# Mixer B attention scores: rotated queries and keys kept as single fp32 tiles in place of high/low fp32r pairs, with the matching semaphores and Pool work

A Trainium2 kernel in raw Bass, reviewed for correctness before it was run.

## The reference

~~~python
import math
import jax, jax.numpy as jnp
from jax import lax
import numpy as np
D_MODEL = 1024
BATCH = 1
SEQ = 1024
DEPTH = 2
DEC_BATCH = 8
DEC_SEQ = 1
PAST_LEN = 4096
PAGE_SIZE = 128
HEAD_DIM = 64
ROT_DIM = HEAD_DIM // 4
ROPE_THETA = 500000.0
DILATED_GROUPS = ((128, 1), (512, 4), (2048, 16))
N_GROUPS_A = len(DILATED_GROUPS)
N_HEADS_A = D_MODEL // HEAD_DIM
N_HEADS_B = D_MODEL // HEAD_DIM
N_KV_HEADS_B = 2
GQA_B = N_HEADS_B // N_KV_HEADS_B
WINDOW_B = 128
BLOCK_B = 128
D_FF = 2816
CONV_W = 3
N_MIXERS = 2
N_LAYERS_A = (DEPTH + 1) // 2
N_LAYERS_B = DEPTH // 2
ALPHA = (2.0 * DEPTH) ** 0.25
BETA = (8.0 * DEPTH) ** -0.25
LN_EPS = 1e-5
NEG_INF = -1e30
SCALE = 1.0 / math.sqrt(HEAD_DIM)
kernel_name = "hybrid_dilated_swa_sink_convffn_step"
def rope(x, pos):
    half = ROT_DIM // 2
    inv_freq = ROPE_THETA ** (-jnp.arange(half, dtype=jnp.float32) * 2.0 / ROT_DIM)
    ang = pos.astype(jnp.float32)[:, None] * inv_freq[None, :]
    ang = ang.reshape((ang.shape[0],) + (1,) * (x.ndim - 3) + (half,))
    cos, sin = jnp.cos(ang), jnp.sin(ang)
    x1, x2, rest = x[..., :half], x[..., half:ROT_DIM], x[..., ROT_DIM:]
    return jnp.concatenate([(x1 * cos - x2 * sin).astype(x.dtype),
                            (x2 * cos + x1 * sin).astype(x.dtype), rest], axis=-1)
def layer_norm(x, g, b):
    xf = x.astype(jnp.float32)
    mu = xf.mean(-1, keepdims=True)
    var = jnp.square(xf - mu).mean(-1, keepdims=True)
    return ((xf - mu) * lax.rsqrt(var + LN_EPS) * g + b).astype(x.dtype)
def band_pair(xb):
    prev = jnp.concatenate([jnp.zeros_like(xb[:, :1]), xb[:, :-1]], axis=1)
    return jnp.concatenate([prev, xb], axis=2)
def masked_softmax_lse(s, mask):
    s = jnp.where(mask, s, NEG_INF)
    m = s.max(axis=-1, keepdims=True)
    e = jnp.exp(s - m)
    den = e.sum(axis=-1, keepdims=True)
    return e / den, (m + jnp.log(den))[..., 0]
def sink_softmax(s, mask, sinks):
    sink = sinks.astype(jnp.float32).reshape((1, N_KV_HEADS_B, GQA_B) + (1,) * (s.ndim - 3))
    s = jnp.where(mask, s, NEG_INF)
    m = jnp.maximum(s.max(axis=-1, keepdims=True), sink)
    e = jnp.exp(s - m)
    return e / (e.sum(axis=-1, keepdims=True) + jnp.exp(sink - m))
def merge_by_denominator(outs, lses):
    o = jnp.stack(outs)
    w = jax.nn.softmax(jnp.stack(lses), axis=0)
    return jnp.sum(w[..., None] * o, axis=0)
def a_project(x, pos, w_qkv):
    B, T, _ = x.shape
    qkv = (x @ w_qkv).reshape(B, T, N_GROUPS_A, 3, N_HEADS_A, HEAD_DIM)
    return rope(qkv[:, :, :, 0], pos), rope(qkv[:, :, :, 1], pos), qkv[:, :, :, 2]
def dilated_band_attention(q, k, v, win, dil):
    B, S, H, Dh = q.shape
    band = win // dil
    L = S // dil
    nb = -(-L // band)
    Lp = nb * band
    def to_classes(t):
        t = t.reshape(B, L, dil, H, Dh).transpose(0, 2, 1, 3, 4).reshape(B * dil, L, H, Dh)
        return jnp.pad(t, ((0, 0), (0, Lp - L), (0, 0), (0, 0))).reshape(B * dil, nb, band, H, Dh)
    qb = to_classes(q)
    kk = band_pair(to_classes(k))
    vv = band_pair(to_classes(v))
    s = jnp.einsum('nbqhd,nbphd->nhbqp', qb, kk).astype(jnp.float32) * SCALE
    i = jnp.arange(band)[:, None]
    p = jnp.arange(2 * band)[None, :]
    dist = band + i - p
    blk = jnp.arange(nb)[:, None, None]
    mask = (dist >= 0) & (dist <= band) & ((blk > 0) | (p >= band))
    probs, lse = masked_softmax_lse(s, mask)
    o = jnp.einsum('nhbqp,nbphd->nbqhd', probs, vv)
    o = o.reshape(B, dil, Lp, H, Dh)[:, :, :L].transpose(0, 2, 1, 3, 4).reshape(B, S, H, Dh)
    lse = lse.transpose(0, 2, 3, 1).reshape(B, dil, Lp, H)[:, :, :L].transpose(0, 2, 1, 3).reshape(B, S, H)
    return o, lse
def mixer_a_prompt(x, pos, w_qkv, w_o):
    B, S, _ = x.shape
    q, k, v = a_project(x, pos, w_qkv)
    outs, lses, states = [], [], []
    for g, (win, dil) in enumerate(DILATED_GROUPS):
        o, lse = dilated_band_attention(q[:, :, g], k[:, :, g], v[:, :, g], win, dil)
        outs.append(o)
        lses.append(lse)
        keep = min(win, S)
        states.append(jnp.stack([k[:, S - keep:, g], v[:, S - keep:, g]], axis=1))
    y = merge_by_denominator(outs, lses).astype(x.dtype).reshape(B, S, N_HEADS_A * HEAD_DIM) @ w_o
    return y, states
def mixer_a_sample(x, pos, bufs, w_qkv, w_o):
    B, T, _ = x.shape
    q, k, v = a_project(x, pos, w_qkv)
    outs, lses, states = [], [], []
    for g, (win, dil) in enumerate(DILATED_GROUPS):
        buf = bufs[g]
        L = buf.shape[2]
        new_st = jnp.concatenate([buf[:, :, T:], jnp.stack([k[:, :, g], v[:, :, g]], axis=1)], axis=2)
        idx = L + jnp.arange(T)[:, None] - dil * jnp.arange(win // dil + 1)[None, :]
        valid = idx >= 0
        in_head = (idx < T)[None, None, :, :, None, None]
        g_head = buf[:, :, jnp.clip(idx, 0, T - 1)]
        g_tail = new_st[:, :, jnp.clip(idx - T, 0, L - 1)]
        kvg = jnp.where(in_head, g_head, g_tail)
        s = jnp.einsum('bthd,btkhd->bhtk', q[:, :, g], kvg[:, 0]).astype(jnp.float32) * SCALE
        probs, lse = masked_softmax_lse(s, valid[None, None])
        outs.append(jnp.einsum('bhtk,btkhd->bthd', probs, kvg[:, 1]))
        lses.append(lse.transpose(0, 2, 1))
        states.append(new_st)
    y = merge_by_denominator(outs, lses).astype(x.dtype).reshape(B, T, N_HEADS_A * HEAD_DIM) @ w_o
    return y, states
def b_project(x, pos, w_qkv, b_qkv):
    B, T, _ = x.shape
    qkv = x @ w_qkv + b_qkv
    nq = N_HEADS_B * HEAD_DIM
    nkv = N_KV_HEADS_B * HEAD_DIM
    q = rope(qkv[..., :nq].reshape(B, T, N_KV_HEADS_B, GQA_B, HEAD_DIM), pos)
    k = rope(qkv[..., nq:nq + nkv].reshape(B, T, N_KV_HEADS_B, HEAD_DIM), pos)
    v = qkv[..., nq + nkv:].reshape(B, T, N_KV_HEADS_B, HEAD_DIM)
    return q, k, v
def mixer_b_prompt(x, pos, w_qkv, b_qkv, sinks, w_o, b_o):
    B, S, _ = x.shape
    q, k, v = b_project(x, pos, w_qkv, b_qkv)
    nb = S // BLOCK_B
    qb = q.reshape(B, nb, BLOCK_B, N_KV_HEADS_B, GQA_B, HEAD_DIM)
    kk = band_pair(k.reshape(B, nb, BLOCK_B, N_KV_HEADS_B, HEAD_DIM))
    vv = band_pair(v.reshape(B, nb, BLOCK_B, N_KV_HEADS_B, HEAD_DIM))
    s = jnp.einsum('bnqhgd,bnphd->bhgnqp', qb, kk).astype(jnp.float32) * SCALE
    i = jnp.arange(BLOCK_B)[:, None]
    p = jnp.arange(2 * BLOCK_B)[None, :]
    dist = BLOCK_B + i - p
    blk = jnp.arange(nb)[:, None, None]
    mask = (dist >= 0) & (dist < WINDOW_B) & ((blk > 0) | (p >= BLOCK_B))
    probs = sink_softmax(s, mask, sinks)
    o = jnp.einsum('bhgnqp,bnphd->bnqhgd', probs, vv).astype(x.dtype).reshape(B, S, N_HEADS_B * HEAD_DIM)
    keep = min(WINDOW_B, S)
    return o @ w_o + b_o, jnp.stack([k[:, S - keep:], v[:, S - keep:]], axis=1)
def mixer_b_sample(x, pos, buf, w_qkv, b_qkv, sinks, w_o, b_o):
    B, T, _ = x.shape
    q, k, v = b_project(x, pos, w_qkv, b_qkv)
    L = buf.shape[2]
    kf = jnp.concatenate([buf[:, 0], k], axis=1)
    vf = jnp.concatenate([buf[:, 1], v], axis=1)
    s = jnp.einsum('bthgd,brhd->bhgtr', q, kf).astype(jnp.float32) * SCALE
    dist = L + jnp.arange(T)[:, None] - jnp.arange(L + T)[None, :]
    mask = (dist >= 0) & (dist < WINDOW_B)
    probs = sink_softmax(s, mask, sinks)
    o = jnp.einsum('bhgtr,brhd->bthgd', probs, vf).astype(x.dtype).reshape(B, T, N_HEADS_B * HEAD_DIM)
    return o @ w_o + b_o, jnp.stack([kf[:, T:], vf[:, T:]], axis=1)
def conv_ffn(x, prev, w_up, conv_w, conv_b, w_down):
    T = x.shape[1]
    gu = x @ w_up
    g, u = gu[..., :D_FF], gu[..., D_FF:]
    gfull = jnp.concatenate([prev.astype(g.dtype), g], axis=1)
    gc = conv_b + sum(conv_w[j] * gfull[:, j:j + T] for j in range(CONV_W))
    return (jax.nn.silu(gc) * u) @ w_down, gfull[:, T:]
def setup_inputs(seed: int = 0) -> dict:
    key = jax.random.key(seed)
    ks = jax.random.split(key, 24)
    f32 = jnp.float32
    def nrm(k, shape, scale):
        return jax.random.normal(k, shape, f32) * scale
    x_prompt = nrm(ks[0], (BATCH, SEQ, D_MODEL), 1.0)
    x_sample = nrm(ks[1], (DEC_BATCH, DEC_SEQ, D_MODEL), 1.0)
    cache_a1 = nrm(ks[2], (N_LAYERS_A, DEC_BATCH, 2, min(DILATED_GROUPS[0][0], PAST_LEN), N_HEADS_A, HEAD_DIM), 1.0)
    cache_a2 = nrm(ks[3], (N_LAYERS_A, DEC_BATCH, 2, min(DILATED_GROUPS[1][0], PAST_LEN), N_HEADS_A, HEAD_DIM), 1.0)
    cache_a3 = nrm(ks[4], (N_LAYERS_A, DEC_BATCH, 2, min(DILATED_GROUPS[2][0], PAST_LEN), N_HEADS_A, HEAD_DIM), 1.0)
    cache_b = nrm(ks[5], (N_LAYERS_B, DEC_BATCH, 2, min(WINDOW_B, PAST_LEN), N_KV_HEADS_B, HEAD_DIM), 1.0)
    state_ffn = nrm(ks[6], (DEPTH, DEC_BATCH, CONV_W - 1, D_FF), 1.0)
    wa = nrm(ks[7], (N_LAYERS_A, D_MODEL, N_GROUPS_A, 3, N_HEADS_A * HEAD_DIM), D_MODEL ** -0.5)
    w_qkv_a = (wa * jnp.array([1.0, 1.0, BETA], f32)[:, None]).reshape(N_LAYERS_A, D_MODEL, -1)
    w_o_a = nrm(ks[8], (N_LAYERS_A, N_HEADS_A * HEAD_DIM, D_MODEL), (N_HEADS_A * HEAD_DIM) ** -0.5 * BETA)
    col_scale_b = jnp.concatenate([jnp.ones(((N_HEADS_B + N_KV_HEADS_B) * HEAD_DIM,), f32),
                                   jnp.full((N_KV_HEADS_B * HEAD_DIM,), BETA, f32)])
    w_qkv_b = nrm(ks[9], (N_LAYERS_B, D_MODEL, (N_HEADS_B + 2 * N_KV_HEADS_B) * HEAD_DIM), D_MODEL ** -0.5) * col_scale_b
    b_qkv_b = nrm(ks[10], (N_LAYERS_B, (N_HEADS_B + 2 * N_KV_HEADS_B) * HEAD_DIM), 0.02)
    sinks_b = nrm(ks[11], (N_LAYERS_B, N_HEADS_B), 0.5)
    w_o_b = nrm(ks[12], (N_LAYERS_B, N_HEADS_B * HEAD_DIM, D_MODEL), (N_HEADS_B * HEAD_DIM) ** -0.5 * BETA)
    b_o_b = nrm(ks[13], (N_LAYERS_B, D_MODEL), 0.02)
    w_up = nrm(ks[14], (DEPTH, D_MODEL, 2 * D_FF), D_MODEL ** -0.5)
    conv_w = nrm(ks[15], (DEPTH, CONV_W, D_FF), 0.5)
    conv_b = nrm(ks[16], (DEPTH, D_FF), 0.02)
    w_down = nrm(ks[17], (DEPTH, D_FF, D_MODEL), D_FF ** -0.5 * BETA)
    ln_g = 1.0 + nrm(ks[18], (DEPTH, 2, D_MODEL), 0.02)
    ln_b = nrm(ks[19], (DEPTH, 2, D_MODEL), 0.02)
    return {"x_prompt": x_prompt, "x_sample": x_sample,
            "cache_a1": cache_a1, "cache_a2": cache_a2, "cache_a3": cache_a3,
            "cache_b": cache_b, "state_ffn": state_ffn,
            "w_qkv_a": w_qkv_a, "w_o_a": w_o_a,
            "w_qkv_b": w_qkv_b, "b_qkv_b": b_qkv_b, "sinks_b": sinks_b, "w_o_b": w_o_b, "b_o_b": b_o_b,
            "w_up": w_up, "conv_w": conv_w, "conv_b": conv_b, "w_down": w_down,
            "ln_g": ln_g, "ln_b": ln_b}
def reference(x_prompt, x_sample, cache_a1, cache_a2, cache_a3, cache_b, state_ffn,
              w_qkv_a, w_o_a, w_qkv_b, b_qkv_b, sinks_b, w_o_b, b_o_b,
              w_up, conv_w, conv_b, w_down, ln_g, ln_b):
    caches_a = (cache_a1, cache_a2, cache_a3)
    pos_p = jnp.arange(x_prompt.shape[1], dtype=jnp.int32)
    pos_s = PAST_LEN + jnp.arange(x_sample.shape[1], dtype=jnp.int32)
    xp, xs = x_prompt, x_sample
    new_a_p = [[] for _ in range(N_GROUPS_A)]
    new_a_s = [[] for _ in range(N_GROUPS_A)]
    new_b_p, new_b_s, new_f_p, new_f_s = [], [], [], []
    for i in range(DEPTH):
        j = i // N_MIXERS
        if i % N_MIXERS == 0:
            hp, st_p = mixer_a_prompt(xp, pos_p, w_qkv_a[j], w_o_a[j])
            hs, st_s = mixer_a_sample(xs, pos_s, [c[j] for c in caches_a], w_qkv_a[j], w_o_a[j])
            for g in range(N_GROUPS_A):
                new_a_p[g].append(st_p[g])
                new_a_s[g].append(st_s[g])
        else:
            hp, st_p = mixer_b_prompt(xp, pos_p, w_qkv_b[j], b_qkv_b[j], sinks_b[j], w_o_b[j], b_o_b[j])
            hs, st_s = mixer_b_sample(xs, pos_s, cache_b[j], w_qkv_b[j], b_qkv_b[j], sinks_b[j], w_o_b[j], b_o_b[j])
            new_b_p.append(st_p)
            new_b_s.append(st_s)
        xp = layer_norm(ALPHA * xp + hp, ln_g[i, 0], ln_b[i, 0])
        xs = layer_norm(ALPHA * xs + hs, ln_g[i, 0], ln_b[i, 0])
        zeros_prev = jnp.zeros((xp.shape[0], CONV_W - 1, D_FF), xp.dtype)
        fp, sp = conv_ffn(xp, zeros_prev, w_up[i], conv_w[i], conv_b[i], w_down[i])
        fs, ss = conv_ffn(xs, state_ffn[i], w_up[i], conv_w[i], conv_b[i], w_down[i])
        new_f_p.append(sp)
        new_f_s.append(ss)
        xp = layer_norm(ALPHA * xp + fp, ln_g[i, 1], ln_b[i, 1])
        xs = layer_norm(ALPHA * xs + fs, ln_g[i, 1], ln_b[i, 1])
    return (xp, xs,
            jnp.stack(new_a_p[0]), jnp.stack(new_a_s[0]),
            jnp.stack(new_a_p[1]), jnp.stack(new_a_s[1]),
            jnp.stack(new_a_p[2]), jnp.stack(new_a_s[2]),
            jnp.stack(new_b_p), jnp.stack(new_b_s),
            jnp.stack(new_f_p), jnp.stack(new_f_s))
_drawn_inputs = setup_inputs
def setup_inputs(seed=0):
    import zlib
    import numpy as np
    out = dict(_drawn_inputs(seed))
    spreads = {}
    factors = {'sinks_b': 25.268, 'b_o_b': 3.823, 'conv_b': 8.0}
    for name, (base, spread) in spreads.items():
        noise = np.random.default_rng([zlib.crc32(name.encode()), seed]).standard_normal(out[name].shape)
        drawn = base * np.exp(spread * noise) if base else spread * noise
        out[name] = __import__('jax').numpy.asarray(drawn.astype(out[name].dtype))
    for name, factor in factors.items():
        out[name] = (out[name] * factor).astype(out[name].dtype)
    return out
~~~

## The kernel before

This version passed the check below.

Parts that the change does not touch are left out, as marked.

~~~python
import math
from contextlib import ExitStack
import numpy as np
import concourse.bass as bass
from concourse import mybir
F32 = mybir.dt.float32
F32R = mybir.dt.float32r
ALU = mybir.AluOpType
ACT = mybir.ActivationFunctionType
AX_X = mybir.AxisListType.X
P = 128
D = 1024
SEQ = 1024
NS = 8
T = SEQ + NS
PAST = 4096
HD = 64
NH = D // HD
ROT = HD // 4
THETA = 500000.0
GROUPS = ((128, 1), (512, 4), (2048, 16))
NG = len(GROUPS)
DIL = [d for _, d in GROUPS]
NKV_B = 2
GQA_B = NH // NKV_B
DFF = 2816
ALPHA = (2.0 * 2) ** 0.25
LN_EPS = 1e-5
SCALE = 1.0 / math.sqrt(HD)
BIG = 1e30
KT = D // P
PAIRS = NH // 2
QT = SEQ // P
FT = DFF // P
CHUNKS = ((0, 352), (352, 352), (704, T - 704))
NCH = len(CHUNKS)
CW = 352
KEYS = 128
# ... lines 39 to 48 left out
def semaphore(nc, name, sems):
    sems.append(nc.alloc_semaphore(name))
# ... lines 51 to 83 left out
SUPER = QT // 2
CHUNKS_AT = ((0, 1, 2), (3, 4), (5, 6), (7, 8))
SPLIT_AT = {0: 1, 1: 2, 3: 3}
TURNED_AT = ((0,), (1, 2), (3, 4), (5,))
# ... lines 88 to 95 left out
def mixer_a(nc, x_hi, x_lo, dram, s_roll):
    ctx = ExitStack()
    sems = []
    with ctx:
        def sb(name, shape, dt=F32):
            return ctx.enter_context(nc.sbuf_tensor("a_" + name, shape, dt))
        def ps(name):
            return ctx.enter_context(nc.psum_tensor("a_" + name, [P, 512], F32))
        def sem(name):
            return semaphore(nc, "a_" + name, sems)
# ... lines 106 to 131 left out
        with ExitStack() as lent:
            def sb_lent(name, shape, dt=F32R):
                return lent.enter_context(nc.sbuf_tensor("a_" + name, shape, dt))
# ... lines 135 to 160 left out
        RD = len(ring)
# ... lines 162 to 194 left out
        NI = PAIRS * NG
        NB = NI * 3
        NU = NI * SUPER
# ... lines 198 to 242 left out
        def _(sp_e):
# ... lines 244 to 322 left out
            sp_e.wait_ge(s_dot, 1)
            sp_e.dma_start(dram["o_scr"].rearrange("(m p) s -> p m s", p=P)[:, :, SEQ:T], ot).then_inc(s_oout, 16)
            sp_e.wait_ge(s_oout, 16 * (PAIRS + 2))
            sp_e.wait_ge(s_vout, 16 * NI)
# ... lines 327 to 329 left out
        def _(act):
            def split_w(b):
                act.wait_ge(w_in[b % 2], 16 * (b // 2 + 1))
                need(act, s_gemm, 3 * (b - 1))
                act.copy(w_hi[:, b % 2], raw[:, b % 2]).then_inc(s_whi, 1)
            split_w(0)
            for i in range(KT):
                act.wait_ge(x_in[i], 16)
                act.copy(x_hi[:, i, :], o[:, (i % 6) // NG, i % NG, :]).then_inc(s_xhi, 1)
            def copy_stats(q):
                need(act, s_sttr, q)
                need(act, s_stout, 16 * (q - 1))
                act.copy(stT[:, :], x_bank[0:96, 0:P]).then_inc(s_stcp, 1)
            def copy_last_stats(w):
                act.wait_ge(s_lst, w + 1)
                act.wait_ge(s_f, PAIRS - 1)
                act.copy(sr[:, w, :, :].rearrange("r g i -> r (g i)"), last_bank[w][0:16, 0:NG * P]).then_inc(s_lcp, 1)
            def weigh(q):
                need(act, s_dd, q)
# ... lines 349 to 360 left out
            def evacuate_o(u):
# ... lines 362 to 366 left out
                src = pv_bank[:, 0:2 * P].rearrange("p (i q) -> p i q", i=2)
                act.copy(pair_tokens(o[:, q % 2, g, 0:SEQ], g, s), pair_shape(src, g)).then_inc(s_oev, 1)
            def turned_probs(u):
                need(act, s_pv, 2 * u)
                for j in range(2):
                    c0 = 2 * first_key(u, j)
                    need(act, s_ptr, 2 * u + j + 1)
                    act.copy(pt[:, j, c0:], pt_bank[j][:, c0:]).then_inc(s_pt, 1)
            def evacuate_v(u, i, s):
                need(act, s_vtr, 2 * i + s + 1)
                need(act, s_pv, 2 * (u - 1))
                act.copy(v[:, 4 * s:4 * s + 4, :].rearrange("p a b -> p (a b)"), x_bank[:, :]).then_inc(s_vev, 1)
            def class_turned(i1, r):
                g1 = i1 % NG
# ... lines 381 to 386 left out
                act.copy(class_tiles(kq[i1 % 2][:, r // 3, :], g1)[:, :, a:b],
                         class_major(qp[:, r % 2, 0:n], g1)).then_inc(s_kq, 1)
            def evacuate(i1, c):
                g1 = i1 % NG
# ... lines 391 to 399 left out
                if c < 3:
                    act.copy(ev[:, c % 2, 0:width], bank[:, 0:width]).then_inc(s_evac, 1)
                elif c < 6:
                    act.mul(ev[:, c % 2, 0:width], bank[:, 0:width], -SCALE).then_inc(s_evac, 1)
                else:
# ... lines 405 to 407 left out
                    a, b = off // DIL[g1], (off + n) // DIL[g1]
                    act.copy(class_tiles(vt[:, 0:SEQ], g1)[:, :, a:b], class_major(bank[:, 0:n], g1)).then_inc(s_evac, 1)
            def body(u, i, s):
                q, g = pair_group(i)
# ... lines 412 to 438 left out
            for half in range(2):
# ... lines 440 to 442 left out
                for g in range(NG):
                    act.wait_ge(s_dtr, half * NG + g + 1)
                    act.copy(pts[:, half, g, :], (pv_bank, gb[0])[(half * NG + g) % 2][:, 0:P]).then_inc(s_dpts, 1)
            for half in range(2):
                store_merged(act, PAIRS - 1, slice(4 * half, 4 * half + 4))
        @block.gpsimd
        def _(pool):
            def split_w(b):
                pool.wait_ge(s_whi, b + 1)
                pool.tensor_tensor(w_lo[:, b % 2], raw[:, b % 2], f32(w_hi[:, b % 2]), ALU.subtract).then_inc(s_wlo, 1)
            def turn(i1, r):
                g1, k = i1 % NG, 6 * i1 + r
# ... lines 455 to 458 left out
                pool.tensor_tensor(qp[:, r % 2, 0:width], ev[:, r % 2, 0:width], cos[:, off:off + width],
                                   ALU.mult).then_inc(s_t2, 1)
                need(pool, s_t1, k + 1)
                need(pool, s_t2, k + 1)
                pool.tensor_tensor(qp[:, r % 2, 0:width], rot[:, 0:width], qp[:, r % 2, 0:width],
                                   ALU.add).then_inc(s_qp, 1)
            pool.memset(vt[HD:P, 0:QT * P], 0.0).then_inc(s_zero, 1)
            pool.wait_ge(s_zero, 1)
# ... lines 467 to 477 left out
            pool.memset(qbd[2], 0.0).then_inc(s_qz, 1)
            pool.wait_ge(s_t2, 6 * NI)
            pool.memset(qbd[0], 0.0).then_inc(s_qz, 1)
            pool.wait_ge(s_t1, 6 * NI)
            pool.memset(qbd[1], 0.0).then_inc(s_qz, 1)
            pool.wait_ge(s_kq, 6 * NI)
# ... lines 484 to 500 left out
            last.then_inc(s_qbd, 1)
            pool.wait_ge(s_qp, 6 * NI)
            for dst, name in ((sel_h, "sel_h"), (sel_b, "sel_b"), (own, "own"), (spread, "spread")):
                pool.dma_start(dst, dram[name]).then_inc(s_dcon, 16)
            pool.wait_ge(s_vout, 16 * NI)
            for g in range(NG):
                pool.dma_start(vs[:, g], dram["vT"][g].rearrange("(m p) s -> p m s", p=P)[:, :, SEQ:T]).then_inc(s_dvs, 16)
        @block.vector
        def _(dve):
            swap = [i ^ (ROT // 2) if i < ROT else i for i in range(32)]
            for i in range(KT):
                dve.wait_ge(s_xhi, i + 1)
                dve.tensor_tensor(x_lo[:, i, :], o[:, (i % 6) // NG, i % NG, :], f32(x_hi[:, i, :]),
                                  ALU.subtract).then_inc(s_xlo, 1)
            dve.wait_ge(s_const, 16 * 6)
            dve.wait_ge(s_zero, 1)
# ... lines 517 to 537 left out
            def factors(q):
# ... lines 539 to 552 left out
                step(q, 7, dve.tensor_copy(f_hi[:, :, :], fw[:, :, :]))
                dve.tensor_tensor(f_lo[:, :, :], fw[:, :, :], f32(f_hi[:, :, :]), ALU.subtract).then_inc(s_f, 1)
            def replicate_stats(w):
                if w == 0:
# ... lines 557 to 592 left out
            def turn(i1, r):
# ... lines 594 to 596 left out
                need(dve, s_qp, k)
                dve.stream_shuffle(rot[:, 0:width], ev[:, r % 2, 0:width], mask=swap).then_inc(s_shuf, 1)
                need(dve, s_shuf, k + 1)
                dve.tensor_tensor(rot[:, 0:width], rot[:, 0:width], sin[:, off:off + width], ALU.mult).then_inc(s_t1, 1)
            def body(u, i, s):
                q, g = pair_group(i)
# ... lines 603 to 627 left out
            def clear_keys():
                dve.wait_ge(s_evac, 9 * NI)
                for half in range(2):
                    dve.memset(key_bank[half][:, 0:NG * kc], 0.0).then_inc(s_gz, 1)
            def smallest(half):
                dve.wait_ge(s_dcon, 64)
# ... lines 634 to 683 left out
        def _(pe):
# ... lines 685 to 708 left out
            def spread_factors(q, j):
# ... lines 710 to 714 left out
                pe.matmul(x_bank[:, 0:NG * P], sel[:, j, :], f_both[:, :, :].rearrange("r g t -> r (g t)"), start=True,
                          stop=True).then_inc(s_fb, 1)
            def scores(u):
                i, s = divmod(u, SUPER)
# ... lines 719 to 723 left out
                for j in range(2):
                    t, w0 = 2 * s + j, first_key(u, j)
                    for h in range(2):
                        rows = slice(HD * h, HD * h + HD)
                        q_cols, k_cols = slice(t * P, (t + 1) * P), slice((t - 1) * P + w0, (t + 1) * P)
                        pe.matmul(s_bank[h][:, 2 * P * j + w0:2 * P * (j + 1)], kq[i % 2][rows, 1, q_cols],
                                  kq[i % 2][rows, 0, k_cols], start=True, stop=True).then_inc(s_scores, 1)
            def weigh_values(u):
                i, s = divmod(u, SUPER)
# ... lines 733 to 889 left out
UP_BLOCKS = 2 * FT
DOWN_PIECES = (8, 8, 6)
FFN_BLOCKS = UP_BLOCKS + KT * len(DOWN_PIECES)
N_BLOCKS = NCH * (KT + FFN_BLOCKS)
N_STAGES = 2 * NCH
RING = 3
AHEAD = (0, 3, 2)
MEAN_AT, VAR_AT = (0, 0, 4), (1, 0, 4)
RES_LAG = (0, 0, 2, 0, 0, 0)
ROWS_AT = NCH * KT + UP_BLOCKS + 4
# ... lines 900 to 911 left out
NORM = [("mean", 0, 0), ("center", 0, 0), ("square", 0, 0)]
# ... lines 913 to 916 left out
LAST = [("mean", 0)] + [(x, k) for x in ("center", "square") for k in range(4)] + [("add", k) for k in (1, 2, 3)]
# ... lines 918 to 939 left out
def trunk(nc, x_hi, x_lo, banks, ring, zb, dram, layer):
# ... lines 941 to 945 left out
    with ctx:
        def sb(name, shape, dt=F32):
            return ctx.enter_context(nc.sbuf_tensor(f"t{layer}_" + name, shape, dt))
        def sem(name):
            return semaphore(nc, f"t{layer}_" + name, sems)
# ... lines 951 to 1082 left out
        def _(act):
            def split(b):
                cols = slice(0, pieces(b) * P)
                act.wait_ge(w_in[b % RING], 16 * (b // RING + 1))
                need(act, s_blk, b - RING + 1)
                act.copy(w_hi[:, b % RING, cols], raw[:, b % RING, cols]).then_inc(s_whi, 1)
            def split_o(c, q):
                src, hi, _ = o_part(c, q)
                act.wait_ge(o_in[q], 16 * (c + 1))
                act.copy(hi, src).then_inc(s_ohi, 1)
            def add_bias(b, c, m):
                n = CHUNKS[c][1]
# ... lines 1095 to 1101 left out
            def high_h(c, m):
                n = CHUNKS[c][1]
                act.wait_ge(s_mul, unit(c, m) + 1)
                act.copy(h_hi[:, m, 0:n], acc[:, unit(c, m) % 3, 0:n]).then_inc(s_hhi, 1)
            def gate_rows(b, c, m):
                n = CHUNKS[c][1]
                act.wait_ge(s_blk, b)
                need(act, s_conv, unit(c, m) - 1)
                need(act, s_save, unit(c, m) - 1)
                act.copy(gbuf[:, m % 2, 2:2 + n], g_bank[m % 2][:, 0:n]).then_inc(s_gev, 1)
            def squares(stage, k):
                n, zz = CHUNKS[stage % NCH][1], z[stage % 2]
# ... lines 1114 to 1180 left out
        def _(pool):
# ... lines 1182 to 1184 left out
            def split(b):
                cols = slice(0, pieces(b) * P)
                pool.wait_ge(s_whi, b + 1)
                pool.tensor_tensor(w_lo[:, b % RING, cols], raw[:, b % RING, cols],
                                   f32(w_hi[:, b % RING, cols]), ALU.subtract).then_inc(s_wlo[0], 1)
            def add_z(kind, c, m):
                if m == 0:
# ... lines 1192 to 1201 left out
            def low_h(c, m):
                n = CHUNKS[c][1]
                pool.wait_ge(s_hhi, unit(c, m) + 1)
                pool.tensor_tensor(h_lo[:, m, 0:n], acc[:, unit(c, m) % 3, 0:n], f32(h_hi[:, m, 0:n]),
                                   ALU.subtract).then_inc(s_hlo, 1)
            def norm(stage, what, k):
                n, zp, part = CHUNKS[stage % NCH][1], stage % 2, stage // NCH
# ... lines 1209 to 1257 left out
        def _(dve):
            def split(b):
                cols = slice(0, pieces(b) * P)
                dve.wait_ge(s_whi, b + 1)
                dve.tensor_tensor(w_lo[:, b % RING, cols], raw[:, b % RING, cols],
                                  f32(w_hi[:, b % RING, cols]), ALU.subtract).then_inc(s_wlo[1], 1)
            def split_o(c, q):
                src, hi, lo = o_part(c, q)
                dve.wait_ge(s_ohi, 4 * c + q + 1)
                dve.tensor_tensor(lo, src, f32(hi), ALU.subtract).then_inc(s_olo, 1)
            def residual(kind, c, m):
                zi, (off, n) = z_index(kind, c, m), CHUNKS[c]
# ... lines 1270 to 1313 left out
            def center(stage, k):
# ... lines 1315 to 1317 left out
                dve.tensor_tensor(zz, zz, mean_bank[:, 0:n].unsqueeze(1).broadcast_to((P, 2, n)),
                                  ALU.subtract).then_inc(s_zc, 1)
            def add_squares(stage, k):
                n = CHUNKS[stage % NCH][1]
# ... lines 1322 to 1338 left out
            def low_x(stage, k):
                off, n = CHUNKS[stage % NCH]
                dve.wait_ge(s_y, KT * stage + 2 * k + 2)
                dve.tensor_tensor(two(x_lo[:, :, off:off + n], k, n), two(z[stage % 2], k, n),
                                  f32(two(x_hi[:, :, off:off + n], k, n)), ALU.subtract).then_inc(s_ln, 1)
            def norm(stage, what, k):
                if what == "center":
# ... lines 1346 to 1395 left out
        def _(pe):
# ... lines 1397 to 1455 left out
            def norm(stage, what):
                n = CHUNKS[stage % NCH][1]
                if what == "mean":
# ... lines 1459 to 1461 left out
                    need(pe, s_zc, 4 * stage)
                    pe.matmul(mean_bank[:, 0:n], mean_w[:, :], sums[:, 0:n], start=True, stop=True).then_inc(s_mean, 1)
                if what == "var":
                    pe.wait_ge(s_red, 4 * (stage + 1))
                    need(pe, s_sd, stage)
                    pe.matmul(var_bank[:, 0:n], mean_w[:, :], sums2[:, 0, 0:n], start=True, stop=True).then_inc(s_var, 1)
            for b in range(N_BLOCKS):
                for stage, what, k in norm_steps(b):
                    norm(stage, what)
                multiply(b)
            for b in range(N_BLOCKS, n_blocks):
                project_ahead(b)
            if final:
                for what, k in LAST:
                    norm(N_STAGES - 1, what)
def mixer_b(nc, x_hi, x_lo, banks, ring, zb, dram):
    ctx = ExitStack()
    sems = []
    with ctx:
        def sb(name, shape, dt=F32):
            return ctx.enter_context(nc.sbuf_tensor("b_" + name, shape, dt))
        def sem(name):
            return semaphore(nc, "b_" + name, sems)
        raw, w_hi, w_lo = ring
        views = mixer_b_constants(zb)
        cos, sin, mask, ident, nsink, bias = (views[name] for name in ("cos", "sin", "mask", "ident", "nsink", "bias"))
        k_hi = sb("k_hi", [P, NKV_B, SEQ], F32R)
        k_lo = sb("k_lo", [P, NKV_B, SEQ], F32R)
        q_hi = sb("q_hi", [P, 2, SEQ], F32R)
        q_lo = sb("q_lo", [P, 2, SEQ], F32R)
        v = sb("v", [P, QT, NKV_B, HD])
        vt = sb("vt", [P, T])
        ev = sb("ev", [P, 2, CW])
        rot = sb("rot", [P, CW])
        t2 = sb("t2", [P, CW])
        qp = sb("qp", [P, 2, CW])
        sp = sb("sp", [P, 3, 2, 2, 2 * P])
        pt = [sb(f"pt{i}", [P, 2, 4 * P]) for i in range(2)]
        o = sb("o", [P, 2, SEQ])
        nm0 = sb("nm0", [P, 3, 2, 2])
        nm = sb("nm", [P, 3, 2, 2])
        ts = sb("ts", [P, 3, 2, 2])
        es = sb("es", [P, 3, 2, 2])
        den = sb("den", [P, 3, 2, 2])
        rden = sb("rden", [P, 3, 2, 2])
        qbd = sb("d_qbd", [P, NS, NKV_B, 16])
        vb = raw[:, 2, :].rearrange("p (b f) -> p b f", b=NS)
        kown = sb("d_kown", [P, NKV_B, NS])
# ... lines 1510 to 1515 left out
        dn = sb("d_dn", [P, 2, PAIRS, 4])
        pn = sb("d_pn", [P, PAIRS, NS])
        om2 = sb("d_om2", [P, 2, HD])
        ot = sb("d_ot", [P, PAIRS, NS])
        ot2 = sb("d_ot2", [P, PAIRS, NS])
        sink = sb("d_sink", [P, 1])
        dsm = sb("d_small", [P, 4, 2])
        nmx, dden, dts, des = (dsm[:, k, :] for k in range(4))
        kd = raw[:, 0:2, :].rearrange("p v (b k) -> p v b k", b=NS)
        om, pts = (sb(name, [P, 2, P])[:, :, :] for name in ("d_om", "d_pts"))
        kc = KEYS + 1
        gb = banks[6:8]
        gemm_bank = gb[0]
        s_bank, pt_bank, v_bank = banks[0:2], banks[2:4], banks[4:6]
        pv_bank = v_bank[0]
        s_prep, s_vt = sem("prep"), sem("vt")
        w_in = [sem("w_in0"), sem("w_in1")]
        s_whi, s_wlo, s_gemm, s_evac = (sem(x) for x in ("whi", "wlo", "gemm", "evac"))
        s_shuf, s_t1, s_t2, s_qp, s_rhi, s_rlo = (sem(x) for x in ("shuf", "t1", "t2", "qp", "rhi", "rlo"))
        r_out = [sem("r_out0"), sem("r_out1")]
        s_vout, s_vtr, s_vev = (sem(x) for x in ("vout", "vtr", "vev"))
        (s_scores, s_masked, s_min, s_shift, s_probs, s_es, s_den, s_rden, s_normed, s_ptr, s_pt, s_pv,
         s_oev) = (sem(x) for x in ("scores", "masked", "min", "shift", "probs", "es", "den", "rden",
                                    "normed", "ptr", "pt", "pv", "oev"))
        o_out = [sem("o_out0"), sem("o_out1")]
        (s_dcon, s_dk, s_dvs, s_dz, s_dkey, s_dmin, s_dexp, s_des, s_dstep, s_dnorm, s_dtr, s_dpts, s_dn, s_dval, s_dom,
         s_dfin, s_dot) = (sem("d_" + x) for x in ("con", "k", "vs", "z", "key", "min", "exp", "es", "step", "norm", "tr", "pts",
                                                   "dn", "val", "om", "fin", "ot"))
        NBLK = 3 + PAIRS
        PER = QT // 2
        NSTEP = PAIRS * PER
        K0, Q0, V, K1 = range(4)
        WEIGHTS = AHEAD + (1,) + tuple(range(4, NBLK))
        FIRST = ((V, 2), (K0, 2), (Q0, 2), (K1, 0), (K1, 1), (K1, 2))
        LEAD = len(FIRST)
        TURNS = [(K0, 0), (Q0, 0), (K0, 1), (Q0, 1), (K0, 2), (Q0, 2)] + [(b, ch) for b in range(K1, NBLK) for ch in range(3)]
        HELD = (0, 2, 1, 3)
        READY = (2, 4, 6, 6)
        EARLY = 9
        PART = 3 * 3 * KT // PER
# ... lines 1556 to 1559 left out
        def pair_of(r):
            b = TURNS[r][0]
            return 0 if b == Q0 else b - 3
        def tokens(r):
            off, width = CHUNKS[TURNS[r][1]]
            return off, width, min(width, SEQ - off)
        def place(r, keys, queries):
            off, width, n = tokens(r)
            return keys[:, int(TURNS[r][0] == K1), off:off + n] if is_key(r) else queries[:, pair_of(r) % 2, off:off + n]
# ... lines 1569 to 1575 left out
        def rotated(s):
            c = projected(s - 1)
            return None if c is None else c + 3
        def lowered(s):
            c = projected(s - 2)
            return None if c is None else c + 3
# ... lines 1582 to 1587 left out
        def _(sp_e):
# ... lines 1589 to 1591 left out
            def store(r):
                off, width, n = tokens(r)
                need(sp_e, s_qp, r + 1)
                rows = slice(HD, 2 * HD) if TURNS[r][0] == K1 else slice(0, HD)
                sp_e.dma_start(dram["kT_b"][rows, off:off + width], qp[0:HD, r % 2, 0:width]).then_inc(r_out[r % 2], 16)
            def store_o(n):
                need(sp_e, s_oev, PER * (n + 1))
                sp_e.dma_start(dram["o_scr"][n * P:(n + 1) * P, 0:SEQ], o[:, n % 2, :]).then_inc(o_out[n % 2], 16)
            load(3)
            load(4)
# ... lines 1602 to 1611 left out
            for kv in range(NKV_B):
                for x in range(2):
                    sp_e.dma_start(vs[HD * x:HD * x + HD, kv, :], dram["vT_b"][HD * kv:HD * kv + HD, SEQ:T]).then_inc(s_dvs, 16)
            def cached_keys():
                sp_e.wait_ge(s_wlo, NBLK - 3)
# ... lines 1617 to 1631 left out
            sp_e.wait_ge(s_dot, 1)
            sp_e.dma_start(dram["o_scr"].rearrange("(m p) s -> p m s", p=P)[:, :, SEQ:T], ot[:, :, :]).then_inc(s_dot, 16)
            for i in range(2):
                sp_e.wait_ge(o_out[i], 16 * PAIRS // 2)
# ... lines 1636 to 1638 left out
        def _(act):
            def split(b):
                act.wait_ge(w_in[slot(b)], 16 * ((b - 3) // 2 + 1))
                act.wait_ge(s_gemm, b - 1 if b < 5 else 3 * (b - 3))
                act.copy(w_hi[:, slot(b)], raw[:, slot(b)]).then_inc(s_whi, 1)
            def evacuate_v(ch):
                off, width = CHUNKS[ch]
# ... lines 1646 to 1651 left out
                b = WEIGHTS[TURNS[r][0]]
                src = banks[HELD[r]] if r < 4 else gb[(r - 3) % 2]
                if r > 3:
                    need(act, s_gemm, r - 2)
                need(act, s_qp, r - 1)
                act.activation(ev[:, r % 2, 0:width], src[:, 0:width], ACT.Identity, bias=bias[:, b:b + 1],
                               scale=1.0 if is_key(r) else -SCALE).then_inc(s_evac, 1)
            def high(r):
                off, width, n = tokens(r)
                need(act, s_qp, r + 1)
                if n < width and is_key(r):
                    act.copy(kown[:, int(TURNS[r][0] == K1), :], qp[:, r % 2, n:width])
                elif n < width:
                    m = pair_of(r)
                    act.wait_ge(s_dz, 2)
                    for h in range(2):
                        rows = slice(HD * h, HD * h + HD)
                        act.copy(qbd[rows, :, 2 * m // GQA_B, 2 * m + h], qp[rows, r % 2, n:width])
                act.copy(place(r, k_hi, q_hi), qp[:, r % 2, 0:n]).then_inc(s_rhi, 1)
            def turned_probs(s):
                for i in range(2):
                    c0 = 2 * first_key(s, i)
                    need(act, s_ptr, 2 * s + i + 1)
                    need(act, s_pv, 2 * s - 2)
                    act.copy(pt[s % 2][:, i, c0:], pt_bank[i][:, c0:]).then_inc(s_pt, 1)
            def evacuate_o(s):
                n, j = divmod(s, PER)
                need(act, s_pv, 2 * s + 2)
                if j == 0:
                    need(act, o_out[n % 2], 16 * (n // 2))
                act.copy(o[:, n % 2, 2 * j * P:2 * (j + 1) * P], pv_bank[:, 0:2 * P]).then_inc(s_oev, 1)
            def exponentials(s):
                need(act, s_min, s + 1)
                for i in range(2):
                    w0 = first_key(s, i)
                    for h in range(2):
                        act.activation(sp[:, s % 3, i, h, w0:], sp[:, s % 3, i, h, w0:], ACT.Exp,
# ... lines 1689 to 1706 left out
            act.wait_ge(s_vtr, 1)
            act.copy(v[:, 0:4].rearrange("p a b c -> p (a b c)"), v_bank[0][:, :]).then_inc(s_vev, 1)
            for r in (7, 8):
                high(r)
            def body(s):
# ... lines 1712 to 1718 left out
                if s < NSTEP:
                    exponentials(s)
                    if s == 0:
                        act.wait_ge(s_vtr, 2)
                        act.copy(v[:, 4:8].rearrange("p a b c -> p (a b c)"), v_bank[1][:, :]).then_inc(s_vev, 1)
                    if j == 1 and n + 5 < NBLK:
                        split(n + 5)
# ... lines 1726 to 1732 left out
                    act.activation(des, dts, ACT.Exp).then_inc(s_des, 1)
                if s == NSTEP:
                    act.wait_ge(s_dtr, 1)
                    act.copy(pts, gemm_bank[:, 0:2 * P].rearrange("p (h c) -> p h c", h=2)).then_inc(s_dpts, 1)
            steps(body)
        @block.gpsimd
        def _(pool):
            def split(b):
                need(pool, s_whi, b - 2)
                need(pool, s_wlo, b - 3)
                pool.tensor_tensor(w_lo[:, slot(b)], raw[:, slot(b)], f32(w_hi[:, slot(b)]), ALU.subtract).then_inc(s_wlo, 1)
            def rotate(r):
                off, width, n = tokens(r)
                need(pool, s_evac, r + 1)
                pool.tensor_tensor(t2[:, 0:width], ev[:, r % 2, 0:width], cos[:, off:off + width],
                                   ALU.mult).then_inc(s_t2, 1)
                need(pool, s_t1, r + 1)
                need(pool, s_t2, r + 1)
                need(pool, s_rhi, r - 1)
                need(pool, r_out[r % 2], 16 * stores_before(r))
                pool.tensor_tensor(qp[:, r % 2, 0:width], rot[:, 0:width], t2[:, 0:width], ALU.add).then_inc(s_qp, 1)
            def cosine(r):
                off, width, n = tokens(r)
                need(pool, s_evac, r + 1)
                need(pool, s_rhi, r - 1)
                need(pool, s_rlo, r - 1)
                need(pool, r_out[r % 2], 16 * stores_before(r))
                pool.tensor_tensor(qp[:, r % 2, 0:width], ev[:, r % 2, 0:width], cos[:, off:off + width],
                                   ALU.mult).then_inc(s_t2, 1)
            def low(r):
                off, width, n = tokens(r)
                need(pool, s_rhi, r + 1)
                need(pool, s_qp, r + 1)
                pool.tensor_tensor(place(r, k_lo, q_lo), qp[:, r % 2, 0:n], f32(place(r, k_hi, q_hi)),
                                   ALU.subtract).then_inc(s_rlo, 1)
            pool.memset(probs[:, :, :], 0.0).then_inc(s_dz, 1)
            pool.memset(qbd[:, :, :, :], 0.0).then_inc(s_dz, 1)
            cosine(0)
            for r in range(EARLY):
                if r + 1 < EARLY:
                    cosine(r + 1)
                low(r)
            def body(s):
                if lowered(s) is not None:
                    low(lowered(s))
                if rotated(s) is not None:
                    rotate(rotated(s))
                n, j = divmod(s, PER)
                if s < NSTEP and j == 1 and n + 5 < NBLK:
                    split(n + 5)
            steps(body)
        @block.vector
        def _(dve):
            swap = [i ^ (ROT // 2) if i < ROT else i for i in range(32)]
            def split(b):
                need(dve, s_whi, b - 2)
                dve.tensor_tensor(w_lo[:, slot(b)], raw[:, slot(b)], f32(w_hi[:, slot(b)]), ALU.subtract).then_inc(s_wlo, 1)
            def rotate(r):
                off, width, n = tokens(r)
                need(dve, s_evac, r + 1)
                need(dve, s_qp, r)
                dve.stream_shuffle(rot[:, 0:width], ev[:, r % 2, 0:width], mask=swap).then_inc(s_shuf, 1)
                need(dve, s_shuf, r + 1)
                dve.tensor_tensor(rot[:, 0:width], rot[:, 0:width], sin[:, off:off + width], ALU.mult).then_inc(s_t1, 1)
            def rotate_early(r):
                rotate(r)
                width = tokens(r)[1]
                need(dve, s_t1, r + 1)
                need(dve, s_t2, r + 1)
                dve.tensor_tensor(qp[:, r % 2, 0:width], rot[:, 0:width], qp[:, r % 2, 0:width], ALU.add).then_inc(s_qp, 1)
            def mask_scores(s):
                n, j = divmod(s, PER)
# ... lines 1805 to 1816 left out
                need(dve, s_min, s + 1)
                dve.tensor_tensor(ts[:, s % 3], nm[:, s % 3], sink, ALU.subtract).then_inc(s_shift, 1)
            def invert(s):
                need(dve, s_probs, 4 * s + 4)
# ... lines 1821 to 1906 left out
        def _(pe):
# ... lines 1908 to 1920 left out
                last.then_inc(s_gemm, 1)
            def part(n, j):
                for k in range(PART * j, PART * (j + 1)):
                    (ch, r), b = divmod(k, 3 * KT), 4 + n
                    (kt, which), (off, width), c = divmod(r, 3), CHUNKS[ch], LEAD + 3 * n + ch
                    if k == 0:
                        need(pe, s_wlo, b - 2)
                    if r == 0:
                        need(pe, s_evac, c + 2)
                    cols = slice(kt * P, (kt + 1) * P)
                    last = pe.matmul(gb[c % 2][:, 0:width], (w_lo if which == 2 else w_hi)[:, slot(b), cols],
                                     (x_lo if which == 1 else x_hi)[:, kt, off:off + width],
                                     start=(r == 0), stop=(r == 3 * KT - 1))
                    if r == 3 * KT - 1:
                        last.then_inc(s_gemm, 1)
            def scores(s):
                n, j = divmod(s, PER)
                kv = 2 * n // GQA_B
                need(pe, s_rlo, READY[j] if n == 0 else 6 + 3 * n + (1, 2, 3, 3)[j])
                if s == 0:
                    pe.wait_ge(s_evac, 4)
                need(pe, s_masked, 4 * s)
                for i in range(2):
                    t, w0 = 2 * j + i, first_key(s, i)
                    for h in range(2):
                        rows = slice(64 * h, 64 * h + 64)
                        qc, kc = slice(t * P, (t + 1) * P), slice((t - 1) * P + w0, (t + 1) * P)
                        product(pe, s_bank[h][:, 2 * P * i + w0:2 * P * (i + 1)],
                                q_hi[rows, n % 2, qc], q_lo[rows, n % 2, qc],
                                k_hi[rows, kv, kc], k_lo[rows, kv, kc], True, True).then_inc(s_scores, 1)
            def transpose_probs(s):
                for i in range(2):
                    need(pe, s_normed, 4 * s + 2 * i + 2)
                    need(pe, s_pt, 2 * (s - 1) + i + 1)
                    for b in range(first_key(s, i) // P, 2):
                        for h in range(2):
                            c = (2 * b + h) * P
                            last = pe.transpose(pt_bank[i][:, c:c + P], sp[:, s % 3, i, h, b * P:(b + 1) * P],
                                                ident[:, :])
                    last.then_inc(s_ptr, 1)
            def weigh_values(s):
                n, j = divmod(s, PER)
                kv = 2 * n // GQA_B
                need(pe, s_oev, s)
                if s == 0:
                    need(pe, s_vev, 2)
                for i in range(2):
                    need(pe, s_pt, 2 * s + i + 1)
                    b0 = first_key(s, i) // P
                    for b in range(b0, 2):
                        kt = 2 * j + i - 1 + b
                        for h in range(2):
                            c = (2 * b + h) * P
                            last = pe.matmul(pv_bank[HD * h:HD * h + HD, P * i:P * (i + 1)], v[:, kt, kv, :],
                                             pt[s % 2][:, i, c:c + P], start=(b == b0), stop=(b == 1),
                                             tile_position=(0, HD * h))
                    last.then_inc(s_pv, 1)
            def key_products():
                pe.wait_ge(s_rhi, 3 * (2 + PAIRS))
                pe.wait_ge(s_evac, len(TURNS))
                pe.wait_ge(s_dk, 16 * 4)
                for half in range(2):
                    for own_key in range(2):
                        for kv in range(NKV_B):
                            for j in range(4):
                                b, c0 = 4 * half + j, half * kc + KEYS * own_key
                                rhs = kown[:, kv, b:b + 1] if own_key else kd[:, kv, b, :]
                                last = pe.matmul(gemm_bank[32 * j:32 * j + 16, c0:c0 + (1 if own_key else KEYS)],
                                                 qbd[:, b, kv, :], rhs, start=(kv == 0), stop=(kv == NKV_B - 1),
                                                 tile_position=(0, 32 * j))
                last.then_inc(s_dkey, 1)
            def turn_sample_probs():
                pe.wait_ge(s_dnorm, 1)
                for half in range(2):
                    last = pe.transpose(gemm_bank[:, half * P:(half + 1) * P], probs[:, half, 0:KEYS], ident[:, :])
                last.then_inc(s_dtr, 1)
            def value_products():
# ... lines 1998 to 2059 left out
ROLLS = 4 * (4 * (8 + 3)) + 2
def build(nc, dram):
    x_hi = nc.alloc_sbuf_tensor("x_hi", [P, KT, T], F32R)
    x_lo = nc.alloc_sbuf_tensor("x_lo", [P, KT, T], F32R)
    s_roll = nc.alloc_semaphore("rolled")
    mixer_a(nc, x_hi, x_lo, dram, s_roll)
    banks = [nc.alloc_psum_tensor(f"bank{i}", [P, 512], F32) for i in range(8)]
    ring = [nc.alloc_sbuf_tensor(name, [P, RING, KT * P], dt) for name, dt in (("raw", F32), ("w_hi", F32R), ("w_lo", F32R))]
    zb = nc.alloc_sbuf_tensor("zb", [P, KT, CW], F32)
# ... lines 2069 to 2121 left out
def lay_out(x_prompt, x_sample, cache_a1, cache_a2, cache_a3, cache_b, state_ffn, w_qkv_a, w_o_a, w_qkv_b,
# ... lines 2123 to 2139 left out
    ins["sink_rows"] = np.tile(np.pad(sinks_b[0], (0, 32 - NH)), 4)[:, None]
# ... lines 2141 to 2153 left out
OUTPUTS = {
# ... lines 2155 to 2157 left out
SCRATCH = {"st_scr": (96, P), "o_scr": (D, T)}
def kernel(**inputs):
# ... lines 2160 to 2163 left out
    dram = {k: nc.dram_tensor(k, v.shape, F32, kind="ExternalInput").ap() for k, v in ins.items()}
    dram.update({k: nc.dram_tensor(k, s, F32, kind="ExternalOutput").ap() for k, s in OUTPUTS.items()})
    dram.update({k: nc.dram_tensor(k, s, F32, kind="Internal").ap() for k, s in SCRATCH.items()})
# ... lines 2167 to 2185 left out
~~~

## The change

The score products of mixer B used three fp32r products over high and low halves of the rotated queries and keys. The change keeps one fp32 copy of each (`qr`, `kr`) and forms every score block with one fp32 matmul. This halves the SBUF held for them and removes the Pool subtraction `low(r)` for each turn. One semaphore, `s_turned`, replaces `s_rhi` and `s_rlo`.

~~~diff
--- before.py
+++ after.py
@@ -1484,12 +1484,10 @@
             return semaphore(nc, "b_" + name, sems)
         raw, w_hi, w_lo = ring
         views = mixer_b_constants(zb)
         cos, sin, mask, ident, nsink, bias = (views[name] for name in ("cos", "sin", "mask", "ident", "nsink", "bias"))
-        k_hi = sb("k_hi", [P, NKV_B, SEQ], F32R)
-        k_lo = sb("k_lo", [P, NKV_B, SEQ], F32R)
-        q_hi = sb("q_hi", [P, 2, SEQ], F32R)
-        q_lo = sb("q_lo", [P, 2, SEQ], F32R)
+        kr = sb("kr", [P, NKV_B, SEQ])
+        qr = sb("qr", [P, 2, SEQ])
         v = sb("v", [P, QT, NKV_B, HD])
         vt = sb("vt", [P, T])
         ev = sb("ev", [P, 2, CW])
         rot = sb("rot", [P, CW])
@@ -1530,9 +1528,9 @@
         pv_bank = v_bank[0]
         s_prep, s_vt = sem("prep"), sem("vt")
         w_in = [sem("w_in0"), sem("w_in1")]
         s_whi, s_wlo, s_gemm, s_evac = (sem(x) for x in ("whi", "wlo", "gemm", "evac"))
-        s_shuf, s_t1, s_t2, s_qp, s_rhi, s_rlo = (sem(x) for x in ("shuf", "t1", "t2", "qp", "rhi", "rlo"))
+        s_shuf, s_t1, s_t2, s_qp, s_turned = (sem(x) for x in ("shuf", "t1", "t2", "qp", "turned"))
         r_out = [sem("r_out0"), sem("r_out1")]
         s_vout, s_vtr, s_vev = (sem(x) for x in ("vout", "vtr", "vev"))
         (s_scores, s_masked, s_min, s_shift, s_probs, s_es, s_den, s_rden, s_normed, s_ptr, s_pt, s_pv,
          s_oev) = (sem(x) for x in ("scores", "masked", "min", "shift", "probs", "es", "den", "rden",
@@ -1666,9 +1664,9 @@
                     act.wait_ge(s_dz, 2)
                     for h in range(2):
                         rows = slice(HD * h, HD * h + HD)
                         act.copy(qbd[rows, :, 2 * m // GQA_B, 2 * m + h], qp[rows, r % 2, n:width])
-                act.copy(place(r, k_hi, q_hi), qp[:, r % 2, 0:n]).then_inc(s_rhi, 1)
+                act.copy(place(r, kr, qr), qp[:, r % 2, 0:n]).then_inc(s_turned, 1)
             def turned_probs(s):
                 for i in range(2):
                     c0 = 2 * first_key(s, i)
                     need(act, s_ptr, 2 * s + i + 1)
@@ -1747,35 +1745,25 @@
                 pool.tensor_tensor(t2[:, 0:width], ev[:, r % 2, 0:width], cos[:, off:off + width],
                                    ALU.mult).then_inc(s_t2, 1)
                 need(pool, s_t1, r + 1)
                 need(pool, s_t2, r + 1)
-                need(pool, s_rhi, r - 1)
+                need(pool, s_turned, r - 1)
                 need(pool, r_out[r % 2], 16 * stores_before(r))
                 pool.tensor_tensor(qp[:, r % 2, 0:width], rot[:, 0:width], t2[:, 0:width], ALU.add).then_inc(s_qp, 1)
             def cosine(r):
                 off, width, n = tokens(r)
                 need(pool, s_evac, r + 1)
-                need(pool, s_rhi, r - 1)
-                need(pool, s_rlo, r - 1)
+                need(pool, s_turned, r - 1)
                 need(pool, r_out[r % 2], 16 * stores_before(r))
                 pool.tensor_tensor(qp[:, r % 2, 0:width], ev[:, r % 2, 0:width], cos[:, off:off + width],
                                    ALU.mult).then_inc(s_t2, 1)
-            def low(r):
-                off, width, n = tokens(r)
-                need(pool, s_rhi, r + 1)
-                need(pool, s_qp, r + 1)
-                pool.tensor_tensor(place(r, k_lo, q_lo), qp[:, r % 2, 0:n], f32(place(r, k_hi, q_hi)),
-                                   ALU.subtract).then_inc(s_rlo, 1)
             pool.memset(probs[:, :, :], 0.0).then_inc(s_dz, 1)
             pool.memset(qbd[:, :, :, :], 0.0).then_inc(s_dz, 1)
             cosine(0)
             for r in range(EARLY):
                 if r + 1 < EARLY:
                     cosine(r + 1)
-                low(r)
             def body(s):
-                if lowered(s) is not None:
-                    low(lowered(s))
                 if rotated(s) is not None:
                     rotate(rotated(s))
                 n, j = divmod(s, PER)
                 if s < NSTEP and j == 1 and n + 5 < NBLK:
@@ -1935,20 +1923,19 @@
                         last.then_inc(s_gemm, 1)
             def scores(s):
                 n, j = divmod(s, PER)
                 kv = 2 * n // GQA_B
-                need(pe, s_rlo, READY[j] if n == 0 else 6 + 3 * n + (1, 2, 3, 3)[j])
+                need(pe, s_turned, READY[j] if n == 0 else 6 + 3 * n + (1, 2, 3, 3)[j])
                 if s == 0:
                     pe.wait_ge(s_evac, 4)
                 need(pe, s_masked, 4 * s)
                 for i in range(2):
                     t, w0 = 2 * j + i, first_key(s, i)
                     for h in range(2):
                         rows = slice(64 * h, 64 * h + 64)
                         qc, kc = slice(t * P, (t + 1) * P), slice((t - 1) * P + w0, (t + 1) * P)
-                        product(pe, s_bank[h][:, 2 * P * i + w0:2 * P * (i + 1)],
-                                q_hi[rows, n % 2, qc], q_lo[rows, n % 2, qc],
-                                k_hi[rows, kv, kc], k_lo[rows, kv, kc], True, True).then_inc(s_scores, 1)
+                        pe.matmul(s_bank[h][:, 2 * P * i + w0:2 * P * (i + 1)], qr[rows, n % 2, qc], kr[rows, kv, kc],
+                                  start=True, stop=True).then_inc(s_scores, 1)
             def transpose_probs(s):
                 for i in range(2):
                     need(pe, s_normed, 4 * s + 2 * i + 2)
                     need(pe, s_pt, 2 * (s - 1) + i + 1)
@@ -1975,9 +1962,9 @@
                                              pt[s % 2][:, i, c:c + P], start=(b == b0), stop=(b == 1),
                                              tile_position=(0, HD * h))
                     last.then_inc(s_pv, 1)
             def key_products():
-                pe.wait_ge(s_rhi, 3 * (2 + PAIRS))
+                pe.wait_ge(s_turned, 3 * (2 + PAIRS))
                 pe.wait_ge(s_evac, len(TURNS))
                 pe.wait_ge(s_dk, 16 * 4)
                 for half in range(2):
                     for own_key in range(2):
~~~

## The check

The check is the build for the chip, then a run in the instruction-level simulator with its race detector on. The run must end, and the outputs must be finite and agree with the reference within bounds. The ways it can end:

A. it passes
B. a data race: two accesses to the same memory (SBUF, PSUM or DRAM) that nothing orders, a PSUM bank conflict among them
C. a semaphore race: a wait that different increments can meet, or an increment or clear that is not ordered with a wait and can change what the wait sees
D. deadlock or hang: instructions wait on each other for ever, whether the build finds the cycle, the simulator stops, or the run times out
E. NaN or inf turns up in an output or on the way
F. wrong values: finite, but they differ from the reference by more than the check allows
G. a read of memory that was never written or still holds another tile's data, or an access out of bounds
H. the build refuses the kernel: no space, an operand or instruction that the hardware rules do not allow, or a check of the builder such as low-precision accumulation
I. the chip stops the program with an error

## The review, before the run

**Counts.** `s_turned` has one producer, the last copy in `high(r)`. `TURNS` has 6 + 8·3 = 30 entries, and `key_products` waits for `3 * (2 + PAIRS)` = 30. For pair 0, `READY = (2, 4, 6, 6)` covers query and key columns 0–255, 0–511, 0–767 and 0–1023 with chunk ends at 352, 704 and 1032. For n ≥ 1, chunk ch of pair n is turn 6+3n+ch, so `6 + 3 * n + (1, 2, 3, 3)[j]` is right. K1 is turns 6–8, ready before pair 4. `s_scores` still gets four increments per step.

**`qr`, `kr`.** ACT writes them and PE reads them after `s_turned`. Reuse of `qr[:, n % 2]` two pairs later is ordered through scores, mask, `s_min` and ACT's own `exponentials`. The old `q_hi` relied on the same chain.

**`qp`.** Its readers are now ACT, the store DMA and, in the early turns, DVE's add in `rotate_early`. `need(pool, s_turned, r - 1)` and the `r_out` wait cover the overwrite. The old `need(pool, s_rlo, r - 1)` guarded Pool's own read, which is gone.

**`s_qp` has two producers**, DVE for r < 9 and Pool afterwards. Pool's first increment follows `need(pool, s_t1, r + 1)` at r = 9. DVE raises that only after `need(dve, s_qp, r)` = 9, so the handover is ordered without `low(8)`.

**`ev`, `rot`.** ACT's `need(act, s_qp, r - 1)` and DVE's `need(dve, s_qp, r)` are unchanged and sufficient.

**Matmul form.** Both operands are fp32, K = 64 rows starting at partition 0 or 64, at most 256 output columns, one bank per head. Mixer A's `scores` has the same form. A full fp32 product should not be less accurate than the split. SBUF use falls by 16 KiB per partition. Every byte of `kr` and `qr` that is read is written first.

**Deadlock.** Waits are only removed or moved to an earlier event, so no new cycle appears.

**Least trusted place: `t2` in Pool's `rotate`.** `t2` is one buffer. `rotate(r)` ends with an add that reads `t2` and raises `s_qp` to r+1. `rotate(r+1)` begins with a multiply that writes `t2`, after only `need(pool, s_evac, r + 2)`.

Before the change, `low(r)` ran on Pool between these two. At s = 3 the order was `low(9)` then `rotate(10)`, and `low` held `need(pool, s_qp, r + 1)`. That wait also retired the add's read of `t2`. It is now gone and nothing replaces it.

With numbers: `rotate(9)` at s = 2 reads `t2` and sets `s_qp` to 10. `rotate(10)` at s = 3 waits for `s_evac` ≥ 11. The evacuation of turn 10 waits only for `s_qp` ≥ 9, which is turn 8. The chain closes only if ACT runs `high(9)`, which needs `s_qp` ≥ 10, before evacuating turn 10.

ACT's body is not shown. The trailing `for r in (7, 8): high(r)` and the r − 1 in the evacuation's wait suggest that evacuation runs about two turns ahead of `high`. In that case only Pool program order separates the read from the write.

Whether the detector accepts program order for a write after a read on one engine cannot be read directly. The old code suggests it does not: `cosine` waited on Pool's own `s_rlo` for exactly such a case. Old `rotate` could omit that wait because other self-waits covered it. The Trainium skill's VectorE page says one engine's program order does not make a read-after-write safe, but it does not settle this direction.

The repair would be `need(pool, s_qp, r)` before the multiply in `rotate`. The early turns use `cosine`, which works in `qp` and never touches `t2`, so they are not exposed.

Chances: A 0.42, B 0.48, C 0.02, D 0.02, E 0.01, F 0.02, G 0.01, H 0.02, I 0.00

Forecast: B

## The result

The version failed with a data race.

~~~text
RaceCondition: Single-core race (core 0)
WRITE(b_t2) without proper synchronization with prior op READ(b_t2) which is Pool instruction #811, but this WRITE is only synchronized with Pool instructions through #810.
Prior Instruction I-26887 :  PL TensorTensor wait:S[b_r_out1]>=16 out=[dt.float32@b_qp_set+352:[[704, 128], [1, 352]]] in=[dt.float32@b_rot_set:[[352, 128], [1, 352]], dt.float32@b_t2_set:[[352, 128], [1, 352]]] op=AluOpType.add  update:S[b_qp]++1
Current Instruction I-26889 :  PL TensorTensor wait:S[b_evac]>=11 out=[dt.float32@b_t2_set:[[352, 128], [1, 352]]] in=[dt.float32@b_ev_set:[[704, 128], [1, 352]], dt.float32@zb_set+352:[[2816, 128], [1, 352]]] op=AluOpType.mult  update:S[b_t2]++1
~~~

## The repair

A later version passed the same check. Against the failing version:

~~~diff
--- before.py
+++ after.py
@@ -1736,18 +1736,19 @@
         @block.gpsimd
         def _(pool):
             def split(b):
                 need(pool, s_whi, b - 2)
                 need(pool, s_wlo, b - 3)
                 pool.tensor_tensor(w_lo[:, slot(b)], raw[:, slot(b)], f32(w_hi[:, slot(b)]), ALU.subtract).then_inc(s_wlo, 1)
             def rotate(r):
                 off, width, n = tokens(r)
                 need(pool, s_evac, r + 1)
+                need(pool, s_qp, r)
                 pool.tensor_tensor(t2[:, 0:width], ev[:, r % 2, 0:width], cos[:, off:off + width],
                                    ALU.mult).then_inc(s_t2, 1)
                 need(pool, s_t1, r + 1)
                 need(pool, s_t2, r + 1)
                 need(pool, s_turned, r - 1)
                 need(pool, r_out[r % 2], 16 * stores_before(r))
                 pool.tensor_tensor(qp[:, r % 2, 0:width], rot[:, 0:width], t2[:, 0:width], ALU.add).then_inc(s_qp, 1)
             def cosine(r):
                 off, width, n = tokens(r)
~~~

## Why

The fault lies in Pool's `rotate(r)` of mixer B. `t2` is a single buffer with no second slot. The multiply at the top of `rotate` writes it, and the add at the bottom reads it:

`pool.tensor_tensor(qp[:, r % 2, 0:width], rot[:, 0:width], t2[:, 0:width], ALU.add).then_inc(s_qp, 1)`

The next call, `rotate(r + 1)`, writes `t2` again after only `need(pool, s_evac, r + 1)`, taken at its own r. Nothing there waits for the earlier add.

The message can be placed in the trips. The writing instruction waits for `S[b_evac]>=11`, so r + 1 = 11 and r = 10. The reading instruction writes `b_qp_set+352`, the odd half of `qp`, which fits r = 9. The early turns 0 to 8 use `cosine`, which never touches `t2`. So `rotate(9)` is the first use of `t2` and `rotate(10)` the first reuse. The race is reported at the first place it can occur.

The wait on `s_evac` could have helped only indirectly, through what ACT had seen. ACT's evacuation of turn 10 waits `need(act, s_qp, r - 1)`, that is `s_qp` ≥ 9. The add of `rotate(9)` is the increment that makes it 10. The tool says the write is synchronized with Pool only through #810, while the add is #811. So nothing ACT did before that evacuation carried `s_qp` ≥ 10. #810 is probably the multiply of `rotate(9)`, which the add awaits through `need(pool, s_t2, r + 1)`; the message does not name it.

A chain to the old add does exist inside `rotate(10)`, but it comes too late. DVE's `rotate(10)` waits `need(dve, s_qp, r)` before it raises `s_t1`, and Pool waits `need(pool, s_t1, r + 1)`. That line stands below the multiply.

Before the change the gap was covered by `low(r)`. Since `lowered(s + 1)` and `rotated(s)` both come from `projected(s - 1)`, `low(r)` ran in the body after the one that ran `rotate(r)`. In that body it came before the next `rotate`. Its lines `need(pool, s_rhi, r + 1)` and `need(pool, s_qp, r + 1)` each implied that the add was complete. Deleting `low` as numerical work also deleted this ordering of `t2`.

The repair is one line, `need(pool, s_qp, r)`, ahead of the multiply. For r = 10 it waits for 10, the value reached when the add of `rotate(9)` completes. The read of `t2` is then finished before the write is issued, so this is a real ordering and not a silenced check. It closes no cycle of waits. For r = 9 it needs the nine increments DVE makes in the early turns. For later r it needs an add already in front of it on Pool.

The rest of the change has no part in the fault: the fp32 tiles `kr` and `qr`, the single matmul, the counts of `s_turned` and the removal of `need(pool, s_rlo, r - 1)` from `cosine`. The repair leaves all of it as it was, and that version passed.

The evidence does not settle how many later pairs of turns were exposed too, because the run stopped at the first. Moving `need(pool, s_t1, r + 1)` above the multiply should order the buffer as well; that is not run.

## On a chip

Probably no harm, though no chip run is shown. The Trainium skill's "GPSIMD Engine Reference" says that each Q7 core serves its own 16 partitions and starts the next instruction once its share of the previous one is finished, and both instructions cover the same 128 partitions of `t2`, so each core would read its part before writing it. That page states its hazard only for reads of partitions another core wrote, so safety for this write after a read is an inference.

## The review in hindsight

The review was right in letter, buffer and line. The deciding step was to ask what else `low(r)` did besides its subtraction: "That wait also retired the add's read of `t2`. It is now gone and nothing replaces it." It then followed `s_evac` ≥ 11 back to ACT's `s_qp` ≥ 9 and found it one increment short. The tool later reported that gap as #811 against #810. The repair it proposed is the one that passed.

Its weak point is weighting, with 0.48 for the race against 0.42 for a pass. The doubt was whether program order on Pool counts for a write after a read. The earlier code was evidence that it does not. `cosine(r)` overwrote the half of `qp` that `low(r - 2)` had read, both on Pool, and it waited on `s_rlo`, which only Pool raises. The review cited that line but gave it little weight.

The other doubt, whether ACT runs `high(9)` before it evacuates turn 10, lay in lines left out above.

## What to carry to other kernels

When an instruction is deleted, list every buffer its waits protected, including those it never touched. Here the waits inside a removed function, either of which was enough, had ordered the reuse of a scratch tile in a neighbouring function, and nothing took their place. For each single-buffered scratch tile, find the wait between the last read of one trip and the first write of the next. Check that it stands above the write and that meeting it implies the read has completed, and do not count program order on the same engine as that wait.
